# A change to a kernel

A Trainium2 kernel in Tile. Each change is traced through the code before it is run; then its result is given, and at the end why.

## The inputs

From the reference program:

~~~python
D_MODEL = 2048
BATCH = 1
SEQ = 256
DEPTH = 2
HEAD_DIM = 128
MIX_WIDTH = D_MODEL
GDN_HEADS = MIX_WIDTH // (2 * HEAD_DIM)
GDN_WIDTH = GDN_HEADS * HEAD_DIM
LRU_WIDTH = MIX_WIDTH - GDN_WIDTH
LRU_BLOCK = HEAD_DIM
LRU_BLOCKS = LRU_WIDTH // LRU_BLOCK
FOX_HEADS = MIX_WIDTH // (2 * HEAD_DIM)
FOX_WIDTH = FOX_HEADS * HEAD_DIM
MOBA_HEADS = (MIX_WIDTH - FOX_WIDTH) // HEAD_DIM
MOBA_WIDTH = MOBA_HEADS * HEAD_DIM
CONV_WIDTH = 4
GDN_CHUNK = 64
LRU_C = 8.0
FOX_Q_BLOCK = 128
MOBA_BLOCK = 256
MOBA_TOPK = 3
MOBA_Q_CHUNK = 16
ROPE_THETA = 500000.0
ROPE_DIM = HEAD_DIM // 4
D_FF = ((8 * D_MODEL + 3 * 256 - 1) // (3 * 256)) * 256
NORM_EPS = 1e-6
N_EVEN = (DEPTH + 1) // 2
N_ODD = DEPTH // 2
AB_SIZES = (GDN_WIDTH, GDN_WIDTH, GDN_WIDTH, GDN_WIDTH, GDN_HEADS, GDN_HEADS, LRU_WIDTH, LRU_WIDTH)
AB_IN = 4 * GDN_WIDTH + 2 * GDN_HEADS + 2 * LRU_WIDTH
CD_SIZES = (FOX_WIDTH, FOX_WIDTH, FOX_WIDTH, FOX_HEADS, MOBA_WIDTH, MOBA_WIDTH, MOBA_WIDTH)
~~~

The reference program's inputs, by name, type and shape:

~~~text
x: float32 [1, 256, 2048]
ab_norm: float32 [1, 2048]
ab_w_in: float32 [1, 2048, 6160]
ab_conv_qkv: float32 [1, 4, 3072]
ab_a_log: float32 [1, 8]
ab_dt_bias: float32 [1, 8]
ab_out_norm: float32 [1, 128]
ab_lru_conv_w: float32 [1, 4, 1024]
ab_lru_conv_b: float32 [1, 1024]
ab_lru_wa: float32 [1, 8, 128, 128]
ab_lru_ba: float32 [1, 1024]
ab_lru_wx: float32 [1, 8, 128, 128]
ab_lru_bx: float32 [1, 1024]
ab_lru_lambda: float32 [1, 1024]
ab_w_out: float32 [1, 2048, 2048]
cd_norm: float32 [1, 2048]
cd_w_in: float32 [1, 2048, 6152]
cd_f_bias: float32 [1, 8]
cd_w_out: float32 [1, 2048, 2048]
ffn_norm: float32 [2, 2048]
ffn_w_gate: float32 [2, 2048, 5632]
ffn_w_up: float32 [2, 2048, 5632]
ffn_w_down: float32 [2, 5632, 2048]
final_norm: float32 [2048]
~~~

## The kernel

This version passes the check below. Parts that the changes do not touch are left out, as marked.

~~~python
import concourse.bass as bass
from concourse import mybir
from concourse.mybir import dt
F32, F32R, I32 = dt.float32, dt.float32r, dt.int32
AF = mybir.ActivationFunctionType
ALU = mybir.AluOpType
AX = mybir.AxisListType
PSUM = bass.MemoryType.PSUM
D = 2048
T = 256
NK = D // 128
NH = 8
FF = 5632
NJ = FF // 128
NB = FF // 512
EPS = 1e-6
SCALE = 128 ** -0.5
_COLS = [("n0", 16), ("n1", 16), ("n2", 16), ("n3", 16), ("cq", 96), ("cl", 32), ("clb", 8),
         ("lba", 8), ("lbx", 8), ("lam", 8), ("on", 1), ("alog", 8), ("dtb", 8), ("fb", 8)]
COL, _o = {}, 0
for _n, _w in _COLS:
    COL[_n] = (_o, _o + _w)
    _o += _w
NCOL = _o
_TABS = [("ident", 128), ("e16", 16), ("e8", 8), ("ones", 128), ("vm", 128), ("u", 128), ("mz", 128), ("mpos", 128),
# ... lines 26 to 30 left out
NTAB = _o
NTAB0 = 280
class Phase:
    def tile(self, *a, **k):
        return self.pool.tile(*a, **k)
def body(tc, A, out):
    nc = tc.nc
    PE, S, V, G = nc.tensor, nc.scalar, nc.vector, nc.gpsimd
    from contextlib import ExitStack
    es = ExitStack()
    pool = lambda name, bufs, **kw: es.enter_context(tc.tile_pool(name=name, bufs=bufs, **kw))
    cst = pool("cst", 1)
    res = pool("res", 1)
    wr = pool("wr", 3)
    wh = pool("wh", 4)
    wl = pool("wl", 3)
    acc = pool("acc", 4, space=PSUM)
    msp = pool("msp", 4, space=PSUM)
    mx, ogp, fp = Phase(), Phase(), Phase()
    loads, more, big, few = [0], [], ["t2", 4], [5]
    spot = {}
    def phase(mixer):
        st = ExitStack()
        sub = lambda name, bufs: st.enter_context(tc.tile_pool(name=name, bufs=bufs))
        ogp.pool = sub("og" if mixer else "hid", 3 if mixer else 1)
        fp.pool = ogp.pool if mixer else sub("fp", 1)
        mx.pool = sub("mx" if mixer else "fx", 1)
        more[:] = [] if mixer else [1]
        loads[0] = -12
        return st
    def ms(shape, name):
        return msp.tile(shape, F32, tag="ms", name=name)
    h = res.tile([128, 2, D], F32, name="h", tag="h", bufs=1)
    kept = pool("kept", 1, space=bass.MemoryType.DRAM).tile([128, 2, D], F32, name="kept")
    X = res.tile([128, NK, 2, T], F32R, name="X", tag="X")
    tab = cst.tile([128, NTAB], F32, name="tab")
    col = cst.tile([128, NCOL], F32, name="col")
# ... lines 68 to 72 left out
    for _ in range(4):
# ... lines 74 to 76 left out
    def rsqrt(y, x, tmp):
        V.tensor_scalar(out=tmp.bitcast(I32), in0=x.bitcast(I32), scalar1=1, scalar2=None, op0=ALU.logical_shift_right)
        V.tensor_scalar(out=y.bitcast(I32), in0=tmp.bitcast(I32), scalar1=-1, scalar2=0x5F3759DF,
                        op0=ALU.mult, op1=ALU.add)
        for _ in range(3):
            V.tensor_tensor(out=tmp, in0=y, in1=y, op=ALU.mult)
            V.scalar_tensor_tensor(out=tmp, in0=tmp, scalar=-0.5, in1=x, op0=ALU.mult, op1=ALU.mult)
            V.scalar_tensor_tensor(out=y, in0=tmp, scalar=1.5, in1=y, op0=ALU.add, op1=ALU.mult)
    def log1p_exp_negabs(y, x, n, name, u=None):
        small = dict(tag="sm", bufs=12) if n <= 16 else dict(tag="sl", bufs=3)
        z = mx.tile([128, n], F32, name=name + "_z", **small)
        z2 = mx.tile([128, n], F32, name=name + "_z2", **small)
        if u is None:
            u = mx.tile([128, n], F32, name=name + "_u", **small)
# ... lines 91 to 103 left out
    def start(gen, pace=2):
        if next(gen, tasks) is not tasks:
            tasks.append([count[0], gen, pace])
    def step(t):
        tasks.remove(t)
        if next(t[1], tasks) is not tasks:
            tasks.append([count[0], *t[1:]])
    def run(gen):
        while True:
            try:
                next(gen)
            except StopIteration as e:
                return e.value
    def need(what):
        while what not in done:
            step(tasks[0])
    def finish():
        while tasks:
            step(tasks[0])
    def tick():
        count[0] += 1
        n = 0
        odd = not more and count[0] % 2
        for t in list(tasks)[::turns[0]]:
            if count[0] - t[0] >= t[2] and n < (2 if more else 4) and not (odd and t[2] > 1):
                step(t)
                n += 1
    def load(src):
        loads[0] += 1
        if more and loads[0] > 0 and loads[0] % 7 in (1, 3, 5, 6):
            raw = mx.tile([128, 1024], F32, name="raw4", tag="raw4", bufs=4)
        else:
            raw = wr.tile([128, 1024], F32, name="raw")
        nc.sync.dma_start(raw, src)
        return raw
    def paired(w):
        return w.rearrange("p (k s r) -> p k r s", k=2, s=2)
    def by_two(x):
        return x.rearrange("p (s r) -> p r s", s=2)
    def in_turn(P):
        return P.rearrange("p (r s) -> p s r", s=2)
    def halves(x):
        return x.rearrange("p (s r) -> p s r", s=2)
    def split(raw):
        hi = wh.tile([128, 1024], F32R, name="whi")
        lo = wl.tile([128, 1024], F32R, name="wlo")
        S.copy(hi, raw)
        V.tensor_sub(lo, raw, hi.bitcast(F32))
        return hi, lo
    def unit(src):
        return split(load(src))
    def wstat(src, wide=False, mid=None, spare=False):
        n = 2 if wide else 1
        P = ms([128, n, T], "Pw") if spare else acc.tile([128, n, T], F32, name="Pw", tag="acc")
# ... lines 158 to 172 left out
    def first(src, n, w):
        m = T + n * 128
        xw = [h.rearrange("p a b -> p (a b)")] + [ogp.tile([128, 4 * D // 2], F32, name=f"xw{i}", tag="og") for i in range(3)]
        xw = [t[:, 0:4 * m].rearrange("p (k n) -> p k n", n=m) for t in xw]
        Ps = [acc.tile([128, T], F32, name="Pw", tag="acc") for _ in range(n)]
# ... lines 178 to 182 left out
        for u in range(NK // 2):
            hi = wh.tile([128, 1024], F32R, name="whi")
            lo = wl.tile([128, 1024], F32R, name="wlo")
# ... lines 186 to 210 left out
    def squares(sq):
# ... lines 212 to 220 left out
        P = ms([128, 2], "Prs")
# ... lines 222 to 224 left out
        dg = nrm["dg"] = mx.tile([128, 2, 128], F32, name="dg", tag="t1", bufs=few[0])
        for t in range(2):
            V.tensor_scalar_mul(dg[:, t], tb["ident"], nrm["rs"][:, t:t + 1])
    def scaled(P, name, scale=1.0, tag="t1", bufs=5):
        a = mx.tile([128, T], F32, name=name, tag=tag, bufs=bufs)
        S.copy(halves(a), in_turn(P[:, 1]))
        V.tensor_tensor(out=halves(a), in0=in_turn(P[:, 0]), in1=halves(a), op=ALU.add)
        if scale == 1.0:
            V.tensor_tensor(out=a, in0=a, in1=nrm["rb"], op=ALU.mult)
        else:
            V.scalar_tensor_tensor(out=a, in0=a, scalar=scale, in1=nrm["rb"], op0=ALU.mult, op1=ALU.mult)
        return a
    def xstat(xk, srcs, tail=0):
        Ps = [acc.tile([128, 512], F32, name=f"Px{t}", tag="acc") for t in range(2)]
        n = len(srcs) * 2
        held = []
        for u, src in enumerate(srcs):
# ... lines 242 to 260 left out
    ssp = res.tile([128, 2, 4], F32, name="ssp")
    nrm = {}
    def sumsq(g, *ts):
        for t in ts or range(2):
            j = (mx.tile([128, 1024], F32, name="junk", tag="a", bufs=1)[:, 0:512] if more else
                 mx.tile([128, 512], F32, name="junk", tag=big[0], bufs=big[1]))
            S.activation(j, h[:, t, g * 512:(g + 1) * 512], AF.Square, accum_out=ssp[:, t, g:g + 1])
    def to_x(g, w, late=False):
        if late:
            yield
        for kt in range(4 * g, 4 * g + 4):
            if kt % 4 and not late:
                yield
            P = ms([128, T], "Pt")
            for t in range(2):
                PE.transpose(P[:, t * 128:(t + 1) * 128], h[:, t, kt * 128:(kt + 1) * 128], tb["ident"])
            S.activation(X[:, kt, 0], P, AF.Copy, scale=w[:, kt:kt + 1])
            V.scalar_tensor_tensor(out=X[:, kt, 1], in0=P, scalar=w[:, kt:kt + 1], in1=X[:, kt, 0].bitcast(F32),
                                   op0=ALU.mult, op1=ALU.subtract)
    def rstd(P=None):
        x = mx.tile([128, 2], F32, name="rx", tag="sm", bufs=12)
        tmp = mx.tile([128, 2], F32, name="rt", tag="sm", bufs=12)
        rs = res.tile([128, 2], F32, name="rs", tag="rs", bufs=2)
        if P is None:
            V.tensor_reduce(out=x, in_=ssp, axis=AX.X, op=ALU.add)
            P = x
        V.tensor_scalar(out=x, in0=P, scalar1=1.0 / D, scalar2=EPS, op0=ALU.mult, op1=ALU.add)
        rsqrt(rs, x, tmp)
        nrm["rs"] = rs
    def rstd_rows():
        dg = nrm["dg"]
        P = ms([128, 2, 128], "Prb")
        for t in range(2):
            PE.matmul(P[:, t], tb["ones"], dg[:, t], start=True, stop=True)
        rb = res.tile([128, T], F32, name="rb", tag="rb", bufs=1)
        S.copy(rb, P.rearrange("p a b -> p (a b)"))
        nrm["rb"] = rb
    def summed(Y, p, last, w):
        def f():
            for t in range(2):
                for c in range(2):
                    hs = h[:, t, (2 * p + c) * 512:(2 * p + c + 1) * 512]
                    V.tensor_tensor(out=hs, in0=Y.F[t, c], in1=hs, op=ALU.add)
            for c in range(2):
                sumsq(2 * p + c)
        def turned(g):
            def f():
                start(to_x(g, w), 1)
                if g == 3:
                    finish()
            return f
        at = [(last.plain[1 + 3 * c], 0) for c in range(2)] if p == 0 else [(Y.plain[-1], 0)] * 2
        return [(Y.plain[-1], 0, f)] + [(*z, turned(2 * p + c)) for c, z in enumerate(at)]
    def norm_then(w):
        def f(g):
            sumsq(g)
            start(to_x(g, w, late=True))
            if g == 3:
                finish()
        return f
    def combine(f, r=None):
        c = (spot["cc4"]() if "cc4" in spot else
             mx.tile([128, 4, 2, 128], F32, name="cc4", **(dict(tag="a", bufs=1) if more else dict(tag="ha", bufs=2))))
        if r is None:
            r = fp.tile([128, 2, 4, 2, 128], F32R, name="comb", tag="comb", bufs=4)
# ... lines 326 to 334 left out
    def combine_x(x4, r=None):
        f = (spot["cf"]() if "cf" in spot else
             mx.tile([128, 4, T], F32, name="cf", **(dict(tag="de", bufs=1) if more else dict(tag="hb", bufs=2))))
        V.tensor_tensor(out=f, in0=x4[:, :, 0].bitcast(F32), in1=x4[:, :, 1].bitcast(F32), op=ALU.add)
        return run(combine([f[:, :, t * 128:(t + 1) * 128] for t in range(2)], r))
    class Step:
        def __init__(self, tag, load, use, ready=None, after=None, unit=None):
            self.tag, self.load, self.use, self.ready, self.after, self.unit = tag, load, use, ready, after, unit
            self.needs, self.free, self.place, self.sum = [], self, None, None
    class Mix:
        def __init__(self, src, x, comb, nd, pool, tag, first=False, places=None):
            self.places = places
            self.pool, self.tag, self.comb, self.ns = pool, tag, comb, len(comb)
            self.n = 2 * (nd - self.ns)
            self.F, self.left = {}, {}
            self.src, self.x = src, x
            sevens = [(self.seven_apart if places else self.seven)(m) for m in comb]
            self.early = [y[i] for i in range(4) for y in sevens]
            self.direct = [y[i] for i in range(4, 7) for y in sevens]
            self.plain = [self.simple(i, u, first) for m in range(nd) if m not in comb for u in (2 * m, 2 * m + 1) for i in range(2)]
            self.after = []
        def bank(self, t, i):
            if (t, i) not in self.F:
                self.F[t, i] = self.pool.tile([128, 512], F32, name=f"F{t}{i}", tag=self.tag)
                self.left[t, i] = [0, self.ns, self.ns + self.n + self.ns * (t * i == 0)]
            return self.F[t, i]
        def add(self, t, i, A, w):
            P = self.bank(t, i)
            z = self.left[t, i]
            hi, lo = (paired(v) for v in w)
            z[0] += 1
            skip = 0 < z[1] < z[0]
            for kk in range(2):
                xh, xl = A(kk)
                PE.matmul(P, xh, hi[:, kk], start=z[0] == 1 and kk == 0, stop=False, skip_group_check=skip)
                PE.matmul(P, xh, lo[:, kk], start=False, stop=False, skip_group_check=skip)
                PE.matmul(P, xl, hi[:, kk], start=False, stop=kk == 1 and z[0] in z[1:], skip_group_check=skip)
        def xs(self, k, t):
            return [self.x(k)[:, j, t * 128:(t + 1) * 128] for j in range(2)]
        def simple(self, i, u, first):
            b = {}
            def use(w, tt=(0, 1)):
                for t in tt:
                    self.add(t, i, lambda kk: self.xs(2 * u + kk, t), w)
            return Step("first" if first else "raw",
                        lambda raw: nc.sync.dma_start(raw, self.src(i, u)), use, unit=(i, use))
        def seven(self, m):
# ... lines 382 to 385 left out
            def get(name, i, u):
                def f(raw):
                    b[name] = raw
                    nc.sync.dma_start(raw, src(i, u))
                return f
            def first_sum():
                V.tensor_tensor(out=b["b11"], in0=b["b11"], in1=b["b12"], op=ALU.add)
                G.dma_start(b["b12"], src(1, 2 * m + 1), accum_op=ALU.add)
                return b["b11"]
            def second_sum():
                V.tensor_tensor(out=b["b11"], in0=b["b11"], in1=b["b22"], op=ALU.add)
                return b["b11"]
            def third_sum():
                G.dma_start(b["b11"], src(0, 2 * m + 1), accum_op=ALU.add)
            y = [Step("ha", get("b11", 0, 2 * m), lambda w: self.add(0, 0, q(0, 0), w)),
                 Step("hb", get("b12", 1, 2 * m), lambda w: self.add(0, 1, cx(0), w), first_sum),
                 Step("hc", get("b22", 1, 2 * m + 1), lambda w: self.add(1, 1, cx(2), w), second_sum, third_sum),
                 Step(None, None, lambda w: self.add(1, 0, cx(1), w), lambda: b["b12"]),
                 Step(None, None, lambda w: self.add(0, 1, cx(3), w), lambda: b["b22"]),
                 Step("raw", get("b21", 0, 2 * m + 1), lambda w: self.add(0, 0, q(1, 0), w)),
                 Step(None, None, lambda w: self.add(1, 0, q(1, 1), w), lambda: b["b11"])]
# ... lines 407 to 409 left out
        def seven_apart(self, m):
            b = {}
            cx = lambda i: lambda kk: [self.comb[m]()[:, j, i, kk] for j in range(2)]
            q = lambda j, t: lambda kk: self.xs(4 * m + 2 * j + kk, t)
            src, place = self.src, lambda tag: self.places(tag, m)
            def get(name, i, u):
                def f(raw):
                    b[name] = raw
                    nc.sync.dma_start(raw, src(i, u))
                return f
            def both(raw):
                get("b11", 0, 2 * m)(raw)
                get("b12", 1, 2 * m)(place("hb"))
            def first_sum():
                b["s"] = place("ha")
                V.tensor_tensor(out=b["s"], in0=b["b11"], in1=b["b12"], op=ALU.add)
                G.dma_start(b["b12"], src(1, 2 * m + 1), accum_op=ALU.add)
            def second_sum():
                V.tensor_tensor(out=b["s"], in0=b["s"], in1=b["b22"], op=ALU.add)
                return b["s"]
            def third_sum():
                G.dma_start(b["s"], src(0, 2 * m + 1), accum_op=ALU.add)
            y = [Step("raw", both, lambda w: self.add(0, 0, q(0, 0), w)),
                 Step(None, None, lambda w: self.add(0, 1, cx(0), w), lambda: b["s"]),
                 Step("hc", get("b22", 1, 2 * m + 1), lambda w: self.add(1, 1, cx(2), w), second_sum, third_sum),
                 Step(None, None, lambda w: self.add(1, 0, cx(1), w), lambda: b["b12"]),
                 Step(None, None, lambda w: self.add(0, 1, cx(3), w), lambda: b["b22"]),
                 Step("raw", get("b21", 0, 2 * m + 1), lambda w: self.add(0, 0, q(1, 0), w)),
                 Step(None, None, lambda w: self.add(1, 0, q(1, 1), w), lambda: b["s"])]
            y[2].needs, y[6].needs = [y[1]], [y[2]]
            y[0].sum, y[2].place = first_sum, lambda: place("hc")
            return y
        def middle(self):
            o = {}
            F = self.F
            def copy():
                o["d"] = spot["de"]() if "de" in spot else mx.tile([128, 2, 512], F32, name="de", tag="de", bufs=1)
                S.copy(o["d"][:, 0], F[0, 0])
            def sums():
                d, e = (o["d"][:, j] for j in range(2))
                V.tensor_tensor(out=d, in0=F[1, 1], in1=d, op=ALU.add)
                V.tensor_tensor(out=e, in0=F[0, 1], in1=d, op=ALU.subtract)
            def back():
                S.copy(F[0, 1], o["d"][:, 1])
            def last():
                d, e = (o["d"][:, j] for j in range(2))
                V.tensor_tensor(out=F[1, 1], in0=e, in1=F[1, 0], op=ALU.subtract)
                V.tensor_tensor(out=F[1, 0], in0=F[1, 0], in1=d, op=ALU.add)
            n = self.ns
            return [(self.early[n - 1], 1, copy), (self.early[3 * n - 1], 1, sums), (self.early[3 * n - 1], 2, back),
                    (self.early[4 * n - 1], 1, last)]
    def by_halves(last):
        held = []
        def use(y, i, f):
            def g(w):
                held.append((i, f, w))
                if len(held) == len(last):
                    for t in range(2):
                        for i1, f1, w1 in sorted(held, key=lambda z: z[0]):
                            f1(w1, (t,))
            return g
        for y in last:
            y.use = use(y, *y.unit)
    def held_order(blocks, held=3):
        order = []
        for Y in blocks:
            by_halves(Y.plain[-held:])
            d, body = list(Y.direct), list(Y.plain)
            order += Y.early
            many = 2 if Y.ns < 3 else 5
            while d or body:
                order += d[:many] + body[:1]
                d, body = d[many:], body[1:]
        return order
    def stream(order, puts, guard=None, wide=2, small=0, tight=None, besides=()):
        at = [0, 0, 0]
        where = {id(y): k for k, y in enumerate(order)}
        g = None
        other = lambda tag, k: spot[tag](k) if tag in spot else fp.tile([128, 1024], F32R, name=tag, tag=tag, bufs=2)
        slots, turn = {}, [0]
        bufs = dict(wr=3, raw=wide, rawb=1, ha=2, hb=2, hc=2)
        sums = [k for k, y in enumerate(order) if y.sum]
        def loads_to(n, must=False):
            while at[2] < min(n, len(order)):
# ... lines 494 to 497 left out
                elif y.tag:
                    extra = y.tag == "raw" and turn[0] % 5 in ((1, 3) if wide == 2 else (1,))
                    if y.tag == "raw" and turn[0] % 5 == 3 and at[2] in besides:
                        extra, y.tag = True, "rawb"
                    tag = y.tag if extra or y.tag in bufs and y.tag != "raw" else "wr"
                    q = slots.setdefault(tag, [])
                    if len(q) == bufs[tag]:
                        k = where[id(q[0])]
                        if k >= at[1]:
                            if not must:
                                return
                            low(k)
                        q.pop(0)
                    q.append(y.free)
                    turn[0] += y.tag in ("raw", "rawb")
                    y.raw = (wr.tile([128, 1024], F32, name="raw") if tag == "wr" else
                             spot[tag](at[2]) if tag in spot else
                             mx.tile([128, 1024], F32, name=tag, tag=tag, bufs=bufs[tag]))
                    y.load(y.raw)
                at[2] += 1
        def ahead(n):
            while at[0] < min(n + 1, len(order)):
# ... lines 520 to 525 left out
                y.hi = (other("thi", k) if k % 6 in (1, 4) and k >= small else
                        wh.tile([128, 1024], F32R, name="whi"))
                S.copy(y.hi, y.raw)
                at[0] += 1
                if at[0] > 1:
                    low(at[0] - 2)
            while at[1] < min(n, len(order)):
                low(at[1])
        def low(k):
            while at[1] <= k:
                y, j = order[at[1]], at[1]
                y.lo = (other("tlo", j) if j % 5 in (1, 3) and j >= small else
                        wl.tile([128, 1024], F32R, name="wlo"))
                V.tensor_sub(y.lo, y.raw, y.hi.bitcast(F32))
                at[1] += 1
                if y.after:
                    y.after()
        for n, y in enumerate(order):
            for f in puts.get(n, []):
                f()
            if y is guard:
                g = tc.manual_schedule(engines={V.engine, S.engine, PE.engine})
                g.__enter__()
            loads_to(n + 8)
            while sums and sums[0] <= n + 5:
                k = sums.pop(0)
                loads_to(k + 1, True)
# ... lines 553 to 562 left out
    def ffn(L, then, fin=None):
        gu, dn = A[f"gu{L}"], A[f"dn{L}"]
        cx, ch, blocks = {}, {}, []
        def turned(Y, hid, j, want):
            o = {}
            def first():
                a = o["a"]
                o["P"] = []
                for t in range(2):
                    P = Y.pool.tile([128, 4, 128], F32, name="Ph", tag=Y.tag)
# ... lines 573 to 577 left out
                if want:
                    f = mx.tile([128, 2, 4, 128], F32, name="f", tag="de", bufs=1)
# ... lines 580 to 582 left out
            def second():
                for P, d in o["P"]:
                    V.tensor_tensor(out=d[:, :, 1], in0=P, in1=d[:, :, 0].bitcast(F32), op=ALU.subtract)
                if want:
                    o["c"] = combine(o["f"])
                    next(o["c"])
            def part():
                next(o["c"])
            def last():
                ch[j] = run(o["c"])
            return o, [(3, first), (4, second)] + ([(6, part), (8, part), (9, last)] if want else [])
        def values(Y, hid, j, want):
            rs = lambda t: nrm["rs"][:, t:t + 1]
            o, later = turned(Y, hid, j, want)
            def gate():
                o["a"] = mx.tile([128, 2, 512], F32, name="a", tag="a", bufs=1)
                for t in range(2):
                    S.activation(o["a"][:, t], Y.F[t, 0], AF.Silu, scale=rs(t))
            def product():
                for t in range(2):
                    v = o["a"][:, t]
                    V.scalar_tensor_tensor(out=v, in0=Y.F[t, 1], scalar=rs(t), in1=v, op0=ALU.mult, op1=ALU.mult)
            return [(Y.plain[-1], 0, gate), (Y.plain[-1], 1, product)] + [(Y.plain[-1], *z) for z in later]
        def residual(Y, p):
            def half(i):
                def f():
                    for t in range(2):
                        hs = h[:, t, (2 * p + i) * 512:(2 * p + i + 1) * 512]
                        V.tensor_tensor(out=hs, in0=Y.F[t, i], in1=hs, op=ALU.add)
                return f
            return [(Y.plain[-1], 0, half(0)), (Y.plain[-1], 1, half(1))]
        hid = ogp.tile([128, 16, 2, T], F32R, name="hid", tag="hid")
        b, events = 0, []
        for groups, down in (((0, 2, 2, 2), (2, 2)), ((2, 2, 2, 2), (2, 2)), ((2, 2, 2), (1, 1))):
            piece = len(groups)
            for j in range(piece + 2):
                space = (msp, "ms") if len(blocks) % 2 else (acc, "acc")
                if j < piece:
                    Y = Mix(lambda i, u, b=b: gu[b, u, i], lambda k: X[:, k], {m: lambda m=m: cx[m] for m in range(groups[j])}, 4,
# ... lines 622 to 624 left out
                else:
                    p = j - piece
                    Y = Mix(lambda i, u, u0=2 * (b - piece), p=p: dn[2 * p + i, u0 + u], lambda k: hid[:, k],
# ... lines 628 to 633 left out
        order, tail = [], []
        for Y in blocks:
# ... lines 636 to 656 left out
        Z, Y = blocks[-2:]
# ... lines 658 to 673 left out
            def add(t, i):
                hs = h[:, t, (2 + i) * 512:(3 + i) * 512]
                V.tensor_tensor(out=hs, in0=Y.F[t, i], in1=hs, op=ALU.add)
            fin(add)
    def small_proj(src, n):
        raw = mx.tile([128, NK, n], F32, name="sraw", tag="t1", bufs=few[0])
        nc.sync.dma_start(raw, src)
        yield
        w = mx.tile([128, NK, 2, n], F32R, name="sw2", tag="t2", bufs=4)
# ... lines 683 to 685 left out
        P = ms([2 * n, 2 * T], "Ps")
# ... lines 687 to 689 left out
        sp = mx.tile([2 * n, 2, T], F32, name="sp", tag=big[0], bufs=big[1])
        S.copy(sp.rearrange("p a (s r) -> p a s r", s=2), P.rearrange("p (a r s) -> p a s r", a=2, s=2))
        for _ in range(2 + (n == 8)):
            yield
        Q = ms([128, 2, n], "Psq")
# ... lines 695 to 698 left out
        o = mx.tile([128, 2, n], F32, name="so", tag="so", bufs=1)
# ... lines 700 to 702 left out
    def conv(P, w, bias=None):
        x = mx.tile([128, T], F32, name="cx", tag="cx", bufs=2)
# ... lines 705 to 710 left out
        c = mx.tile([128, T], F32, name="cv", tag="cv", bufs=4)
# ... lines 712 to 719 left out
    def mixer0():
        W = A["w0w"]
        beta = mx.tile([128, 2, NH], F32, name="beta")
        gg = mx.tile([128, 2, NH], F32, name="gg")
        eG = mx.tile([128, 2, 2, NH], F32, name="eG")
        neG = mx.tile([128, NH], F32, name="neG")
        eye = mx.tile([128, 128], F32R, name="eye")
        low = mx.tile([128, 1, 128], F32R, name="low")
        c8 = mx.tile([128, 8], F32, name="c8")
        decs = []
        def gates():
            xs = mx.tile([128, 24], F32, name="xs")
            e = mx.tile([128, 48], F32, name="e")
            y = mx.tile([128, 24], F32, name="y24")
# ... lines 734 to 756 left out
            dall = ogp.tile([128, NH * 256 + 32], F32, name="dec", tag="og")
# ... lines 758 to 760 left out
            ghi = mx.tile([128, 2, NH], F32R, name="ghi", tag="sm", bufs=12)
            glo = mx.tile([128, 2, NH], F32, name="glo", tag="sm", bufs=12)
            vmr = mx.tile([128, 128], F32R, name="vmr")
# ... lines 764 to 766 left out
            def rates(hds):
                if hds[0] >= NH:
                    return
                hi, lo = vgs[hds[0]] = [mx.tile([128, 2, 2, 128], F32R, name="vg", tag="t2", bufs=4) for _ in range(2)]
                for i, hd in enumerate(hds):
                    for ch in range(2):
                        S.activation(hi[:, ch, i], tb["u"], AF.Copy, scale=ghi[:, ch, hd:hd + 1].bitcast(F32))
                V.tensor_tensor(out=lo, in0=tb["u"].unsqueeze(1).unsqueeze(1).to_broadcast([128, 2, 2, 128]),
                                in1=glo[:, :, hds[0]:hds[0] + 2].unsqueeze(3).to_broadcast([128, 2, 2, 128]), op=ALU.mult)
            def sums(hds):
                P = ms([128, 2, 2, 128], "Pd")
                whole = P.rearrange("p a b c -> p (a b) c")
                PE.matmul(whole, eye, low[:, 0:1].to_broadcast([128, 4, 128]), start=True, stop=False)
                hi, lo = (g.rearrange("p a b c -> p (a b) c") for g in vgs.pop(hds[0]))
                PE.matmul(whole, vmr, hi, start=False, stop=False)
                PE.matmul(whole, vmr, lo, start=False, stop=True)
                d = dall[:, hds[0] * 256:hds[0] * 256 + 512].rearrange("p (i c n) -> p c i n", i=2, c=2)
                S.copy(d, P)
# ... lines 785 to 802 left out
        HS = mx.tile([128, 8, T], F32, name="HS", tag="hs", bufs=1)
        def lru_tile(n, P, lw):
            R, XI = lsc[0][:, 0], lsc[0][:, 1]
# ... lines 806 to 816 left out
        def lru_scan():
            while not all(f"lru{n}" in done for n in range(8)):
                yield
            R, XI = lsc[0][:, 0], lsc[0][:, 1]
# ... lines 821 to 827 left out
            for n in range(0, 10, 2):
                if n < 8:
                    a2 = mx.tile([128, 2, T], F32, name="a2", tag="t2", bufs=4)
# ... lines 831 to 848 left out
        hst = mx.tile([128, 2, NH, 2, 128], F32, name="hst", tag="hst", bufs=1)
        kts = mx.tile([128, NH, 128], F32, name="kts", tag="kts", bufs=1)
        def head_conv(hd, i, P, dst):
            c = conv(P, cl["cq"][:, 4 * (8 * i + hd):4 * (8 * i + hd) + 4])
            if dst is None:
                S.activation(c, c, AF.Silu)
                return c
            for ch in range(2):
                S.activation(dst[ch], c[:, ch * 128:(ch + 1) * 128], AF.Silu)
        def pair_task(pr):
# ... lines 859 to 862 left out
            x, tmp, r = (mx.tile([128, 2, 2, 2], F32, name=f"ss{i}", tag="sm", bufs=12) for i in range(3))
            for j, hd in enumerate(hds):
# ... lines 865 to 871 left out
                for which in range(2):
                    for ch in range(2):
                        sq = mx.tile([128, 128], F32, name="sq", tag="t2", bufs=4)
# ... lines 875 to 879 left out
            if h0 == 0:
                cols[gr] = mx.tile([128, 4, 2, 4], F32, name="cc", tag="cc", bufs=2)
# ... lines 882 to 887 left out
            for hh, hd in enumerate(hds, h0):
# ... lines 889 to 902 left out
                if hh == 0:
                    mats[gr] = ogp.tile([128, 4, 8, 128], F32, name="gsc", tag="og")
                    G.memset(mats[gr][:, 2:], 0.0)
                CA = mats[gr][:, 0:2]
# ... lines 907 to 916 left out
        def group_task(gr):
# ... lines 918 to 922 left out
            Xi = mx.tile([128, 8, 32], F32, name="Xi", tag="xi", bufs=1)
            Vc = mx.tile([128, 8, 32], F32, name="Vc", tag="t1", bufs=few[0])
            L = mx.tile([128, 8, 16], F32, name="L16", tag="l16", bufs=3)
            Xs = mx.tile([128, 8, 16], F32, name="X16", tag="l16", bufs=3)
            tmp = mx.tile([128, 8, 16], F32, name="tmp16", tag="l16", bufs=3)
            quarters = [slice(32 * i, 32 * i + 32) for i in range(4)]
            compact = lambda: mx.tile([128, 8, 32], F32, name="xt", tag="xt", bufs=1)
            def turned():
                xt = compact()
                V.transpose(out=xt, in_=Xi)
                return xt
# ... lines 934 to 951 left out
                V.tensor_scalar_mul(Xi[:, :, 16 * i:16 * i + 16], Xs, tb["half"][:, i:i + 1])
# ... lines 953 to 959 left out
            V1 = mx.tile([128, 8, 16], F32, name="V1", tag="t1", bufs=few[0])
# ... lines 961 to 972 left out
            V1 = mx.tile([128, 8, 32], F32, name="V3", tag="t1", bufs=few[0])
# ... lines 974 to 1006 left out
            for ch in range(2):
                z = [heads[hd][1][:, ch] for hd in hds]
                yield
                if ch == 1:
                    zt = mx.tile([128, 4, 128], F32, name="zv", tag="t2", bufs=4)
# ... lines 1012 to 1022 left out
                y = mx.tile([128, 4, 128], F32, name="y", tag="t2", bufs=4)
                S.copy(y, Py)
                yield
                if ch == 0:
                    PS = ms([128, 4, 128], "PS")
                    for hh, hd in enumerate(hds):
                        PE.matmul(PS[:, hh], heads[hd][2], y[:, hh], start=True, stop=True)
                    Sst = mx.tile([128, 4, 128], F32, name="Sst", tag="Sst", bufs=1)
# ... lines 1031 to 1034 left out
                o = mx.tile([128, 4, 128], F32, name="orw", tag="orw", bufs=2)
# ... lines 1036 to 1047 left out
            so = mx.tile([128, 2, 4], F32, name="sso", tag="sm", bufs=12)
            for ch, o in enumerate(outs):
                for hh in range(4):
                    j = mx.tile([128, 128], F32, name="junk2", tag="t2", bufs=4)
                    S.activation(j, o[:, hh], AF.Square, accum_out=so[:, ch, hh:hh + 1])
            yield
            r2 = mx.tile([128, 2, 4], F32, name="rq4b", tag="sm", bufs=12)
            r3 = mx.tile([128, 2, 4], F32, name="rq4c", tag="sm", bufs=12)
# ... lines 1056 to 1066 left out
            if gr == 0:
                mats["O"] = ogp.tile([128, 8, 2, T], F32R, name="Od", tag="og")
            yield
            for ch, o in enumerate(outs):
                PT = ms([128, 4, 128], "PT")
# ... lines 1072 to 1075 left out
                V.scalar_tensor_tensor(out=d[:, :, 1], in0=PT, scalar=cl["on"][:, 0:1], in1=d[:, :, 0].bitcast(F32),
                                       op0=ALU.mult, op1=ALU.subtract)
            done.add(f"group{gr}")
        def zproj(zg):
            Ps = xstat(lambda k: X[:, k], [A["w0x"][zg, u] for u in range(8)])
            zsil = mx.tile([128, 2, 512], F32, name="zsil", tag="zs", bufs=2)
            for t in range(2):
                S.activation(zsil[:, t], Ps[t], AF.Silu, scale=nrm["rs"][:, t:t + 1])
            zs[zg] = zsil
        waiting, qks, vals = [], {}, {}
        def convs(n):
            for hd, which, P in [waiting.pop(0) for _ in waiting[:n]]:
                if hd not in qks:
                    qks[hd] = [mx.tile([128, 2, 128], F32, name="qk0", tag="qk0", bufs=4), hst[:, 0, hd]]
                c = head_conv(hd, (1, 0, 2)[which], P, [q[:, which] for q in qks[hd]] if which < 2 else None)
                if which == 2:
                    vals[hd] = c
                elif which == hd % 2 == 1:
                    start(pair_task(hd // 2), 1)
        def ready():
            rstd_rows()
            start(gates(), 1)
            convs(2)
        order = [(2 * p + i, which) for p in range(4) for i, which in ((0, 0), (0, 1), (1, 0), (1, 1), (0, 2), (1, 2))]
# ... lines 1100 to 1121 left out
        lsc.append(ogp.tile([128, 2, 8, T], F32, name="lsc", tag="og"))
        for n in range(8):
            lw = mx.tile([128, 2, 128], F32, name="lw", tag="t1", bufs=few[0])
# ... lines 1125 to 1127 left out
        Ol = ogp.tile([128, 8, 2, T], F32R, name="Ol", tag="og")
        us = []
        def gated():
            for n in range(0, 8, 2):
                while f"hs{n + 1}" not in done or len(us) < n + 2:
                    yield
                for i in (n, n + 1):
                    tc.keep_in_program_order(S.activation(us[i], us[i], AF.Gelu_apprx_tanh))
                for i in (n, n + 1):
                    V.tensor_tensor(out=us[i], in0=us[i], in1=HS[:, i], op=ALU.mult)
                    S.copy(Ol[:, i, 0], us[i])
                    V.tensor_sub(Ol[:, i, 1], us[i], Ol[:, i, 0].bitcast(F32))
                yield
            done.add("gated")
        start(gated(), 1)
        wo, pre = A["wo0"], []
        for n in range(8):
            if n == 3:
                need("group1")
                soon = mx.tile([128, 4, 1024], F32, name="soon", tag="hst", bufs=1)
# ... lines 1148 to 1152 left out
        Od, cx, held = mats["O"], {}, {}
        def place():
            need("gated")
            parts = [ogp.tile([128, 4, 1024], F32, name="held", tag="og"),
                     mx.tile([128, 2, 1024], F32, name="hc", tag="hs", bufs=1)]
            held.update(ha=[parts[0][:, 0], parts[0][:, 1]], hb=[parts[0][:, 2], parts[0][:, 3]],
                        hc=[parts[1][:, 0], parts[1][:, 1]], turn=dict(ha=0, hb=0, hc=0))
            more_hi = mx.tile([128, 4, 1024], F32R, name="thl", tag="hst", bufs=1)
            held.update(thi=[more_hi[:, 0], more_hi[:, 1]], tlo=[more_hi[:, 2], more_hi[:, 3]])
            held["turn"].update(thi=0, tlo=0)
        def next_of(tag):
            def f(_):
                held["turn"][tag] += 1
                return held[tag][held["turn"][tag] % 2]
            return f
        def comb_of(m):
            f = mx.tile([128, 4, T], F32, name="cf", tag="kts", bufs=1)
            c = mx.tile([128, 4, 2, 128], F32, name="cc4", tag="zs", bufs=2)
            spot.update(cf=lambda: f, cc4=lambda: c)
            r = X[:, 8 + 4 * m:12 + 4 * m].rearrange("p a b c -> p (a b c)").rearrange("p (j i k n) -> p j i k n", j=2, i=4, k=2)
            cx[m] = combine_x(Od[:, 4 * m:4 * m + 4], r)
        spot.update({tag: next_of(tag) for tag in ("ha", "hb", "hc", "thi", "tlo")})
        spot["raw"] = lambda _: mx.tile([128, 1024], F32, name="raw", tag="zs", bufs=2)
        spot["de"] = lambda: mx.tile([128, 2, 512], F32, name="de", tag="kts", bufs=1)
        xk = lambda k: Od[:, k] if k < 8 else Ol[:, k - 8]
        blocks = [Mix(lambda c, u, p=p: wo[2 * p + c, u], xk, {m: lambda m=m: cx[m] for m in range(2 * p)}, 4,
                      acc, "acc", first=p == 0) for p in range(2)]
        order = held_order(blocks)
        for y, raw in zip(order, pre):
            y.tag, y.raw = None, raw
        where = {id(y): k for k, y in enumerate(order)}
        puts = {2: [lambda: comb_of(0)], 5: [lambda: comb_of(1)], 7: [place]}
        for p, Y in enumerate(blocks):
            for y, w, f in (Y.middle() if p else []) + summed(Y, p, blocks[1], cl["n1"]):
                puts.setdefault(where[id(y)] + 1 + w, []).append(f)
        stream(order, puts, wide=1, small=10, tight=blocks[0].plain[-1])
        spot.clear()
    def mixer1():
        nonlocal h
        lf = mx.tile([128, 2, NH], F32, name="lf")
        lw = mx.tile([128, 2, 40], F32, name="lfw")
        nf = mx.tile([40, 3, 128], F32R, name="nf", tag="Sst", bufs=1)
        def forget():
            ff = yield from small_proj(A["w1s"], 8)
            xf = mx.tile([128, 2, NH], F32, name="xf", tag="nl", bufs=1)
# ... lines 1198 to 1217 left out
        rope = mx.tile([128, 2, 2, 1, 32], F32, name="rope")
        nc.sync.dma_start(rope, A["rope"])
        vv = []
        cmb = ogp.tile([128, 2, 2, 4, 2, 128], F32R, name="cmb", tag="og", bufs=2)
        Of = ogp.tile([128, 8, 2, T], F32R, name="Of", tag="og", bufs=2)
        rq = mx.tile([128, 2], F32, name="rq")
        cx, wo = [{}, {}], A["wo1"]
        Om = []
        def comb_of(m):
            if m < 2:
                cx[0][m] = combine_x(X[:, 4 * m:4 * m + 4], cmb[:, m])
                return
            third = ogp.tile([128, 2, 4, 2, 128], F32R, name="third", tag="half", bufs=2)
            cx[0][m] = combine_x(X[:, 4 * m:4 * m + 4], third)
        room, temps, held = [], [], {}
        def leave():
            for t in range(2):
                G.dma_start(kept[:, t], h[:, t])
            room.append(res.tile([128, 4, 1024], F32, name="room", tag="h", bufs=1))
        def restore(c):
            def f():
                nonlocal h
                if c == 0:
                    h = res.tile([128, 2, D], F32, name="h", tag="h", bufs=1)
                cs = slice(512 * c, 512 * c + 512)
                G.dma_start(h[:, :, cs], kept[:, :, cs])
            return f
        def place(tag, m):
            if m == 2:
                return room[0][:, ("ha", "hb", "hc").index(tag)]
            if (tag, m) not in held:
                held[tag, m] = mx.tile([128, 1024], F32, name=tag, tag=tag, bufs=2)
            return held[tag, m]
        def in_place(f, c):
            spot.update(cf=lambda: f.rearrange("p (k n) -> p k n", k=4),
                        cc4=lambda: c.rearrange("p (i k n) -> p i k n", i=4, k=2))
        def comb_of_heads(m):
            if not temps:
                temps.append(ogp.tile([128, 2, 2, 1024], F32, name="temps", tag="og", bufs=2))
            in_place(*(temps[0][:, m, i] for i in range(2)))
            r = X[:, 4 * m:4 * m + 4].rearrange("p a b c -> p (a b c)").rearrange("p (j i k n) -> p j i k n", j=2, i=4, k=2)
            cx[1][m] = combine_x(Of[:, 4 * m:4 * m + 4], r)
            spot.pop("cf"), spot.pop("cc4")
        def rates():
            rstd()
            V.tensor_scalar_mul(rq, nrm["rs"], -SCALE)
        def attend(i, hd, q, k, O):
            if i == 0:
                sel = mx.tile([40, 128], F32R, name="sel", tag="kt", bufs=2)
# ... lines 1267 to 1271 left out
            for dst, qs, ks in ((sc[:, 0], q[:, 0], k[:, 0]), (wide, q[:, 1], k.rearrange("p a b -> p (a b)"))):
                PE.matmul(dst, qs, ks, start=i == 1, stop=i == 1 or dst is wide)
            p = mx.tile([128, 3, 128], F32, name="pr", tag="t2", bufs=4)
            m = mx.tile([128, 2], F32, name="mxx", tag="sm", bufs=12)
            s = mx.tile([128, 2], F32, name="sxx", tag="sm", bufs=12)
            blocks = (p[:, 0], p[:, 1:3].rearrange("p a b -> p (a b)"))
            for b, (x, mask) in enumerate(((sc[:, 0], tb["mpos"]), (wide, tab[:, TAB["mz"][0]:TAB["mpos"][1]]))):
                V.tensor_tensor_reduce(out=blocks[b], in0=x, in1=mask, scale=1.0, scalar=3e38, op0=ALU.add, op1=ALU.min,
                                       accum_out=m[:, b:b + 1])
            for b in range(2):
                S.activation(blocks[b], blocks[b], AF.Exp, scale=-1.0, bias=m[:, b:b + 1], accum_out=s[:, b:b + 1])
            V.reciprocal(s, s)
            for b in range(2):
                S.activation(blocks[b], blocks[b], AF.Copy, scale=s[:, b:b + 1])
            yield
            PT = ms([128, 3, 128], "PpT")
            for b in range(3):
                PE.transpose(PT[:, b], p[:, b], tb["ident"])
            pt = mx.tile([128, 3, 128], F32, name="pt", tag="t2", bufs=4)
# ... lines 1291 to 1299 left out
        def spaced(gen, lag, gap):
            for _ in range(lag):
                yield
            for _ in gen:
                for _ in range(gap):
                    yield
        def values(Y, i):
            pairs = (((0, 0), (0, 1)), ((1, 1), (1, 0))) if Y.ns else (((0, 0), (1, 0)), ((0, 1), (1, 1)))
            def f(j):
                def g():
                    if j == 0:
                        vv.append(ogp.tile([128, 2, 1024], F32, name="vv", tag="half", bufs=2))
                    for t, c in pairs[j]:
                        S.activation(vv[i][:, t, c * 512:(c + 1) * 512], Y.F[t, c], AF.Copy, scale=nrm["rs"][:, t:t + 1])
                return g
            return [(Y.plain[-1], 2 * j, f(j)) for j in range(2)]
        def heads(Y, i, half):
            a, qk = {}, []
            def scaled_rows(t):
                def f():
                    for w in (1, 0) if t else (0, 1):
                        x = a[t, w] = mx.tile([128, 4, 128], F32, name="aq", tag="a", bufs=3)
                        S.activation(x.rearrange("p a b -> p (a b)"), Y.F[t, w], AF.Copy, scale=(nrm["rs"] if w else rq)[:, t:t + 1])
                        if i == 1:
                            r, tabs = x[:, :, 0:32], [rope[:, t, j].to_broadcast([128, 4, 32]) for j in range(2)]
                            sw = mx.tile([128, 4, 32], F32, name="sw", tag="t1", bufs=few[0])
                            for c in (0, 16):
                                V.tensor_tensor(out=sw[:, :, c:c + 16], in0=r[:, :, 16 - c:32 - c], in1=tabs[1][:, :, c:c + 16], op=ALU.mult)
                            V.tensor_tensor(out=r, in0=r, in1=tabs[0], op=ALU.mult)
                            V.tensor_tensor(out=r, in0=r, in1=sw, op=ALU.add)
                return f
            def turn(t):
                def f():
                    for w in range(2):
                        if t == 0:
                            qk.append(mx.tile([128, 4, 2, 128], F32, name="qk", tag="qk", bufs=2))
                        P = ms([128, 4, 128], "Pq")
                        for j in range(4):
                            PE.transpose(P[:, j], a[t, w][:, j], tb["ident"])
                        S.copy(qk[w][:, :, t], P)
                return f
            def begin():
                if i == half == 0:
                    need("forget")
                if i == 1:
                    Om.append(ogp.tile([128, 4, 2, T], F32R, name="Om", tag="half", bufs=2) if half == 0 else X[:, 12:16])
                for j in range(4):
                    O = Om[half][:, j] if i else Of[:, 4 * half + j]
                    lag, gap = (2 * j, 2) if i == half == 1 else (3 * j, 4)
                    start(spaced(attend(i, 4 * half + j, qk[0][:, j], qk[1][:, j], O), lag, gap), 1)
            return [(Y.plain[-1], w, f) for w, f in ((0, scaled_rows(0)), (2 + i, turn(0)), (2 + i, scaled_rows(1)), (4 + i, turn(1)), (5 + i, begin))]
        few[0] = 2
        big[:] = ["a", 3]
        events, blocks = [], []
        residual = lambda Y, p: summed(Y, p, blocks[7], cl["n3"])
        parts = ((values, 0), (heads, 0, 0), (heads, 0, 1), (values, 1), (heads, 1, 0), (heads, 1, 1), (residual, 0), (residual, 1))
        for b, (after, *args) in enumerate(parts):
            j = int(after is residual)
            src, x = ((lambda c, u, b=b: A["w1x"][2 * b + c, u], lambda k: X[:, k]),
                      (lambda c, u, p=args[0]: wo[2 * p + c, u], lambda k: Of[:, k] if k < 8 else Om[k // 4 - 2][:, k % 4]))[j]
            Y = Mix(src, x, {m: lambda m=m, j=j: cx[j][m] for m in range(3 if b in (1, 2, 3) else 2 if b else 0)}, 4, acc, "acc",
                    first=b == 0, places=place)
            blocks.append(Y)
        order = held_order(blocks, 2)
        for (after, *args), Y in zip(parts, blocks):
            events += (Y.middle() if Y.ns else []) + after(Y, *args)
        where = {id(y): k for k, y in enumerate(order)}
        puts = {}
        for y, w, f in [(order[3], 0, rates), (order[4], 0, lambda: start(forget(), 1)), (order[5], 0, lambda: comb_of(0)),
                        (order[7], 0, lambda: comb_of(1)), (order[1], 0, leave), (order[8], 0, lambda: comb_of(2)),
                        *((blocks[6].early[1 + c], 0, restore(c)) for c in range(4)),
                        (blocks[5].direct[-1], 0, lambda: comb_of_heads(0)),
                        (blocks[5].plain[3], 0, lambda: comb_of_heads(1))] + events:
            puts.setdefault(where[id(y)] + 1 + w, []).append(f)
        for u in range(4, 8):
            puts.setdefault(where[id(blocks[6].plain[2 * u - 8])], []).append(lambda u=u: (need(f"head1{2 * u - 8}"), need(f"head1{2 * u - 7}")))
        spot["rawb"] = lambda _: room[0][:, 3]
        stream(order, puts, wide=1, besides=range(where[id(blocks[1].early[0])], where[id(blocks[6].early[0])]))
        spot.clear()
        big[:] = ["t2", 4]
    with phase(True):
# ... lines 1381 to 1387 left out
    def first_half(g, twice=False):
        if g is None:
            fo.append(res.tile([128, 3, D], F32, name="fin", tag="X"))
# ... lines 1391 to 1405 left out
        def mean(t, i):
            V.scalar_tensor_tensor(out=(z, x)[i][t], in0=ssp[:, t, 2 + i:3 + i], scalar=1.0 / D,
                                   in1=z[t] if i else part[:, t:t + 1], op0=ALU.mult, op1=ALU.add)
        def root(t):
            S.activation(y[t], ssp[:, t, 3:4], AF.Sqrt, scale=1.0 / D, bias=z[t])
        def rate(t):
            V.reciprocal(z[t], y[t])
            V.scalar_tensor_tensor(out=y[t], in0=x[t], scalar=z[t], in1=y[t], op0=ALU.mult, op1=ALU.add)
            V.reciprocal(y[t], y[t])
        def ready(t, g, eng=nc.sync):
            if g < 2:
                S.activation(o[:, t, cs[g]], o[:, t, cs[g]], AF.Copy, scale=y[t])
            else:
                V.scalar_tensor_tensor(out=o[:, t, cs[g]], in0=h[:, t, cs[g]], scalar=y[t], in1=o[:, 2, cs[g]],
                                       op0=ALU.mult, op1=ALU.mult)
            eng.dma_start(out[:, t, cs[g]], o[:, t, cs[g]])
# ... lines 1422 to 1432 left out
    part, pre, xf, yf, zf = (res.tile([128, 2], F32, name=f"fin{i}") for i in range(5))
# ... lines 1434 to 1436 left out
def layout(inputs):
    import numpy as np
    I = {k: np.asarray(v) for k, v in inputs.items()}
    f = np.float32
    ca = np.ascontiguousarray
    def wtiles(w, cols):
        return ca(np.stack([w[:, c:c + 128].reshape(-1, 128, 128).reshape(2, 8, 128, 128).transpose(0, 2, 1, 3).reshape(2, 128, -1)
                            for c in cols]))
    def xgroups(w, cols):
        return ca(np.stack([w[:, c:c + 512].reshape(-1, 2, 128, 256, 2).transpose(0, 2, 1, 4, 3).reshape(-1, 128, 1024)
                            for c in cols]))
# ... lines 1448 to 1482 left out
    half = 16
# ... lines 1484 to 1494 left out
def kernel(**inputs):
# ... lines 1496 to 1501 left out
    A = {n: nc.dram_tensor(f"in_{n}", a.shape, dt.from_np(a.dtype), kind="ExternalInput").ap() for n, a in arrays.items()}
    out = nc.dram_tensor("out_h", (128, 2, D), F32, kind="ExternalOutput").ap()
# ... lines 1504 to 1508 left out
~~~

## The check

Each version is built for the chip and then run in the instruction-level simulator with its race detector on. The run must end, and the outputs must be finite and agree with the reference within bounds. A version can fail by a data race, a semaphore race, a deadlock, NaN or inf, wrong values, a read of memory that it has not written, or a refusal by the build. The simulator fills memory that was never written with NaN and refuses most reads of bytes that still belong to an earlier tile. Tile gives a tile its slot at its first write; tiles of one tag take their slots in the order in which the code first writes them, while other ready work may be reordered; a deadlock over slots is found when the kernel is built. The race detector takes semaphore waits and drains, with what follows from them, as order. Queue order serves between TensorE's matmuls and transposes, except in the row-tile case below; on another engine it does not order a compute instruction's write after an earlier compute instruction's read, whatever the distance. It also counts as data races, when nothing orders them, two engines on one PSUM bank and 32-partition quadrant, reads included; two matmuls from different row tiles of one tiling mode into one bank and quadrant; and two Pool instructions in which different Q7 cores both read or both write the same 16 partitions, the cores being counted from each operand's start partition. A wait on an engine's compute instruction covers its earlier compute instructions. Most reads of SBUF or PSUM bytes last written under another tensor's name are refused, padding included.

## Change 1, to the kernel above

~~~diff
--- before.py
+++ after.py
@@ -470,12 +470,18 @@
             return g
         for y in last:
             y.use = use(y, *y.unit)
-    def held_order(blocks, held=3):
-        order = []
+    def held_order(blocks, held=3, mixed=0):
+        order, tail = [], []
         for Y in blocks:
             by_halves(Y.plain[-held:])
             d, body = list(Y.direct), list(Y.plain)
-            order += Y.early
+            e = list(Y.early)
+            r = -(-len(e) // max(len(tail), 1))
+            while e or tail:
+                order += e[:r] + tail[:1]
+                e, tail = e[r:], tail[1:]
+            if Y is blocks[0] and mixed:
+                body, tail = body[:-mixed], body[-mixed:]
             many = 2 if Y.ns < 3 else 5
             while d or body:
                 order += d[:many] + body[:1]
@@ -1357,10 +1363,10 @@
             j = int(after is residual)
             src, x = ((lambda c, u, b=b: A["w1x"][2 * b + c, u], lambda k: X[:, k]),
                       (lambda c, u, p=args[0]: wo[2 * p + c, u], lambda k: Of[:, k] if k < 8 else Om[k // 4 - 2][:, k % 4]))[j]
-            Y = Mix(src, x, {m: lambda m=m, j=j: cx[j][m] for m in range(3 if b in (1, 2, 3) else 2 if b else 0)}, 4, acc, "acc",
+            Y = Mix(src, x, {m: lambda m=m, j=j: cx[j][m] for m in range(3 if b in (1, 2, 3) else 2 if b else 0)}, 4, *((msp, "ms") if b == 1 else (acc, "acc")),
                     first=b == 0, places=place)
             blocks.append(Y)
-        order = held_order(blocks, 2)
+        order = held_order(blocks, 2, 4)
         for (after, *args), Y in zip(parts, blocks):
             events += (Y.middle() if Y.ns else []) + after(Y, *args)
         where = {id(y): k for k, y in enumerate(order)}
~~~

### Trace

1. The diff, hunk by hunk.
 - `held_order`: gains `mixed`. The last `mixed` steps of block 0's `plain` are held back as `tail` and dealt into the next block's `early`, one after every `r` early steps. It touches step indices, and with them load, sum and split times.
 - `Mix(...)` in `mixer1`: block 1 takes its four [128, 512] banks from `msp`, tag "ms" (4 slots), instead of `acc`.
 - The call becomes `held_order(blocks, 2, 4)`. The `puts` keyed on `order[1]`, `order[3]` to `order[8]` keep their numbers.

2. The new order. Block 0 has no comb, so `early` and `direct` are empty and `plain` has 16 steps. Its body becomes 12 steps (0 to 11) and `tail` 4. Block 1 has ns = 3: `early` 12, `direct` 9, `plain` 4. r = -(-12 // 4) = 3. Order: 12, 13, 14 are the `y[0]` of m = 0, 1, 2; 15 tail; 16 to 18 `y[1]`; 19 tail; 20 to 22 `y[2]`; 23 tail; 24 to 26 `y[3]`; 27 tail; direct from 28. Before, block 1's `y[0]` steps stood at 16, 17, 18. For the mixer0 call `mixed` is 0 and `tail` empty, so r = len(e) and the order is as before.

3. Are the banks of two blocks open together a PSUM problem? Block 0 holds 4 "acc" slots and block 1 holds 4 "ms" slots, each one bank of 512 fp32. The Trainium skill's PSUM page says `first_mm` clears bits only in the bank that it writes, so a start in one block leaves the other's partial sums alone. Block 0's banks are read by `values` at n = 28 and 30, before block 2 takes "acc" at 41. This closes.

4. Can `turn(0)` get "ms" slots? `scaled_rows(0)` at n = 41 reads F[0,0] and F[0,1], which gives two slots back, and the two "Pq" tiles come at 43. `scaled_rows(1)` then reads the other two banks. The "a" tag has 3 slots: two for t = 0, one for `a[1, 1]`, and `a[1, 0]` follows `turn(0)`. No cycle is seen there. `forget` also uses "ms" and starts at n = 5; its remaining lines are left out, so nothing is built on it.

5. Do the middle sums still land before their readers? `early[2]` is index 14, so `copy` runs at 16; `early[8]` is 22, so `sums` runs at 24 and `back` at 25; `early[11]` is 26, so `last` runs at 28, ahead of the first direct step. Closed.

6. by_halves now holds step 23 until step 27. Its hi is a "whi" tile (23 % 6 = 5), its lo a "tlo" tile (23 % 5 = 3). After it, "whi" goes to 24, 26, 27, which makes four; 29 then needs one of the four slots back. "tlo" goes to 26, then 28 needs one of the two slots back. The matmuls of 27 use the splits of 23 and 27 only, so 28 and 29 merely wait.

7. Which other things are tied to indices? `comb_of(0)`, `comb_of(1)` and `comb_of(2)` are put at `where[...] + 1`: n = 6, 8 and 9. Each calls `combine_x`, which without `spot["cf"]` takes `mx.tile(..., name="cf", ... dict(tag="hb", bufs=2))`, and `combine` takes "cc4" with `dict(tag="ha", bufs=2)`, as `more` is empty in this phase. In `mixer1`, `spot["cf"]` is set only by `in_place`, later.

8. The same tags are taken by `place`: `held[tag, m] = mx.tile([128, 1024], F32, name=tag, tag=tag, bufs=2)` for m = 0 and 1. These tiles stay in `held` and are used again by every later block. So two slots of "hb" are occupied for good once m = 0 and m = 1 are placed. Are all three "cf" tiles still ahead of them?

9. The loads. `y[0].load` is `both`, which calls `get("b12", 1, 2 * m)(place("hb"))`. `stream` has `while sums and sums[0] <= n + 5: ... loads_to(k + 1, True)`, and `sums` lists the steps with `.sum`, the `y[0]` steps. In the old order these were 16, 17, 18: forced at n = 11, 12, 13. `loads_to(n + 8)` can reach index 16 at n = 9 at the earliest, and `puts` for n run first in the trip, so `cf` of m = 2 came before any "hb" placed. In the new order they are 12, 13, 14: forced no later than n = 7, 8, 9.

10. By hand in the new order. n = 6: puts write cf(0). n = 7: index 12 is loaded at the latest, so hb(0) is placed. n = 8: puts write cf(1); then index 13 is forced, so hb(1) is placed. n = 9: puts run first and ask for cf(2). If `loads_to(n + 8)` gets to them sooner, hb(0) and hb(1) only come earlier still. On every variant hb(0) and hb(1) precede cf(2) among the first writes of "hb".

11. What does cf(2) wait for? Both slots of "hb" belong to hb(0) and hb(1). A slot comes back only when all accessors of its tile are done, and those include the steps of blocks 2 onward, since `held["hb", 0]` is returned each time. cf(2) feeds `cx[0][2]`, the operand `cx(0)` of block 1's step 18 and of its later comb steps. Without those matmuls their split tiles are never freed ("whi" has 4 slots, "wlo" 3, the others 2), so the splits of block 2, which read hb(0), cannot come. cf(2) waits on hb(0), hb(0) on block 2, block 2 on block 1, block 1 on cf(2).

12. Could reordering help? First writes within one tag follow the code's order, so cf(2) cannot pass hb(0) or hb(1). The "ha" tag ("cc4" against the `b["s"]` places) is under the same pressure, though the line that calls `first_sum` is left out.

13. Weighing. The moved banks and the delayed tail close. The earlier placement of the persistent "hb" tiles, before the third comb has taken its temporary from the same two slots, is a circular wait on every schedule. The forecast is a deadlock over slots, found when the kernel is built.

Verdict before the run: it deadlocks (chance of passing: 5 in 100).

### Result

The version deadlocked.

~~~text
DeadlockException: Deadlock detected!
Tile fin_18862 (needed by I-18863, InstDMACopy from kernel.py::1397) is waiting for a slot of tag 'X' of pool 'res' (bufs=1); all of that tag's slots are held by X_80.
Tile sel_11252 (needed by I-11253, InstTensorCopy from kernel.py::1273) is waiting for a slot of tag 'kt' of pool 'mx' (bufs=2); all of that tag's slots are held by sel_11144, sel_11192.
Tile cf_10515 (needed by I-10516, InstTensorTensor from kernel.py::338) is waiting for a slot of tag 'hb' of pool 'mx' (bufs=2); all of that tag's slots are held by hb_10490, hb_10494.
Tile h_12805 (needed by I-12806, InstDMACopy from kernel.py::1249) is waiting for a slot of tag 'h' (without tag= or offset=, a tile's tag is its name) of pool 'res' (bufs=1); all of that tag's slots are held by room_10347.
Tile raw_10837 (needed by I-10838, InstDMACopy from kernel.py::418) is waiting for a slot of tag 'raw' (without tag= or offset=, a tile's tag is its name) of pool 'mx' (bufs=1); all of that tag's slots are held by raw_10492.
Tile raw_10813 (needed by I-10814, InstDMACopy from kernel.py::418) is waiting for a slot of tag 'raw' (without tag= or offset=, a tile's tag is its name) of pool 'wr' (bufs=3); all of that tag's slots are held by raw_10639, raw_10698, raw_10753.
If the tiles on a line above must be live at the same time, raise bufs= for their tag or give some of them another tag.
  line 1510, in kernel: with _tile.TileContext(nc) as tc:
~~~

## Trying a fix

Steps 9 to 11 found it: `cf_10515` waits for "hb", whose two slots `hb_10490` and `hb_10494` hold. `held_order(blocks, 2, 4)` set it off. The message does not give `cf_10515` its m, so all three `comb_of` calls must precede the loads of indices 12 and 13.

~~~diff
--- before.py
+++ after.py
@@ -1372,6 +1372,6 @@
         where = {id(y): k for k, y in enumerate(order)}
         puts = {}
-        for y, w, f in [(order[3], 0, rates), (order[4], 0, lambda: start(forget(), 1)), (order[5], 0, lambda: comb_of(0)),
-                        (order[7], 0, lambda: comb_of(1)), (order[1], 0, leave), (order[8], 0, lambda: comb_of(2)),
+        for y, w, f in [(order[3], 0, rates), (order[4], 0, lambda: start(forget(), 1)), (order[2], 0, lambda: comb_of(0)),
+                        (order[3], 0, lambda: comb_of(1)), (order[1], 0, leave), (order[4], 0, lambda: comb_of(2)),
                         *((blocks[6].early[1 + c], 0, restore(c)) for c in range(4)),
                         (blocks[5].direct[-1], 0, lambda: comb_of_heads(0)),
~~~

The combs now run at n = 3, 4 and 5. `loads_to(n + 8)` cannot reach index 12 before n = 5, and puts come first, so every "cf" and "cc4" precedes the persistent tiles. Bufs and space totals stay. `third` still precedes `vv` in "half". The remaining risk is `forget` meeting block 1's four "ms" banks, or a split wait in the left-out lines; no "ms" wait is in the message, so a pass is likely. Chance of passing: 80 in 100.

The patched version passed the check.

The run confirms that the earlier puts end the deadlock; it did not test the moves singly, nor was the patched version run on a chip. The patch cures the fault for the check, giving up the later, wider spacing of the three combs. "all three `comb_of` calls must precede the loads of indices 12 and 13" is too strong: `cf(2)` could also fall between the two "hb" placements. "ha", shared by `cc4`, is covered by the same edit. The earliest load times rest on the printed lines of `stream`; lines 494 to 497, 520 to 525 and 553 to 562 are left out and are taken not to load further ahead.

## Why change 1 failed

The deciding rule is the check's: tiles of one tag are first written in the code's order, so a temporary asked for after two kept tiles in a two-slot tag waits on them. The slot use is from the code. In the passing kernel index 16 was reachable at n = 9 at the earliest, and that trip's `puts` run first, so all three `cf` came before any "hb" placement.

Which `cf` blocks first is not printed. Index 12 is forced by n = 7 (`sums[0] <= n + 5`), and the ids of the two kept tiles have only `raw_10492` listed between them, so likely one loading pass placed both by then. The blocked tile is then likely `cf` for m = 1, asked for at n = 8 and wanted by step 17. Later blocks keep its slot, and they wait on block 1, which needs that comb.

On a chip. The build stops while the instructions are being ordered, so no program exists and nothing reaches a chip.

The trace in hindsight. Steps 8 to 10 decided it: permanent "hb" tiles are placed before a `cf` that shares the two slots. Steps 11 and 13 name only `cf(2)`, which is also stuck behind the kept tiles; they miss that `cf(1)` likely blocks first. Step 10's "n = 8: puts write cf(1); then index 13 is forced" is likely not the order that ran, though its conclusion about m = 2 holds in either order. Step 12's doubt about "ha" rested on a left-out call; the message has no "ha" line, and in the patched version all three `cc4` are first written before any load of index 12.

To carry over. When steps are moved earlier in a stream, list each tag whose tiles are kept for later blocks and check that every temporary sharing that tag is still first written before the kept tiles fill the last of its slots, counting the earliest load as well as the forced one.
